# A change to a kernel

A Trainium2 kernel in raw Bass. Each change is traced through the code before it is run; then its result is given, and at the end why.

## The inputs

From the reference program:

~~~python
D_MODEL = 1024
BATCH = 1
SEQ = 256
DEPTH = 1
NORM_EPS = 1e-5
ATT_HEAD_DIM = 128
ATT_HEADS_PER_GROUP = 4
DILATED_GROUPS = ((128, 1), (512, 4), (2048, 16))
N_ATT_GROUPS = len(DILATED_GROUPS)
N_ATT_HEADS = N_ATT_GROUPS * ATT_HEADS_PER_GROUP
ATT_OUT_WIDTH = ATT_HEADS_PER_GROUP * ATT_HEAD_DIM
REL_BUCKETS = 32
REL_MAX_DIST = 2048
RET_HEADS = 4
RET_DK = 128
RET_DV = 256
RET_CHUNK = 128
ROPE_BASE = 10000.0
PROJ_SPLITS = (
    N_ATT_HEADS * ATT_HEAD_DIM, N_ATT_HEADS * ATT_HEAD_DIM, N_ATT_HEADS * ATT_HEAD_DIM,
    RET_HEADS * RET_DK, RET_HEADS * RET_DK,
    RET_HEADS * RET_DV, RET_HEADS * RET_DV,
    D_MODEL, D_MODEL,
)
PROJ_WIDTH = sum(PROJ_SPLITS)
PROJ_OFFSETS = tuple(int(v) for v in np.cumsum(PROJ_SPLITS)[:-1])
N_EXPERTS = 32
TOP_K = 4
D_EXPERT = 1024
SWIGLU_LIMIT = 7.0
SWIGLU_ALPHA = 1.702
MOE_BLOCK = 256
kernel_name = "hybrid_dilated_retention_moe_block"
_drawn_inputs = setup_inputs
def setup_inputs(seed: int = 0) -> dict:
    key = jax.random.key(seed)
    ks = jax.random.split(key, 16)
    D = D_MODEL
    nrm = jax.random.normal
    ret_w = RET_HEADS * RET_DV
    return {
        "x": nrm(ks[0], (BATCH, SEQ, D), jnp.float32),
        "norm_mix_g": 1.0 + 0.02 * nrm(ks[1], (DEPTH, D), jnp.float32),
        "w_in": nrm(ks[2], (DEPTH, D, PROJ_WIDTH), jnp.float32) * D ** -0.5,
        "rel_bias": 0.5 * nrm(ks[3], (REL_BUCKETS, N_ATT_HEADS), jnp.float32),
        "w_att_branch": nrm(ks[4], (DEPTH, ATT_OUT_WIDTH, D), jnp.float32) * ATT_OUT_WIDTH ** -0.5,
        "w_ret_branch": nrm(ks[5], (DEPTH, ret_w, D), jnp.float32) * ret_w ** -0.5,
        "w_out": nrm(ks[6], (DEPTH, D, D), jnp.float32) * D ** -0.5,
        "norm_ffn_g": 1.0 + 0.02 * nrm(ks[7], (DEPTH, D), jnp.float32),
        "w_router": nrm(ks[8], (DEPTH, D, N_EXPERTS), jnp.float32) * D ** -0.5,
        "b_router": 0.01 * nrm(ks[9], (DEPTH, N_EXPERTS), jnp.float32),
        "w1": nrm(ks[10], (DEPTH, N_EXPERTS, D, 2 * D_EXPERT), jnp.float32) * D ** -0.5,
        "b1": 0.01 * nrm(ks[11], (DEPTH, N_EXPERTS, 2 * D_EXPERT), jnp.float32),
        "w2": nrm(ks[12], (DEPTH, N_EXPERTS, D_EXPERT, D), jnp.float32) * D_EXPERT ** -0.5,
        "b2": 0.01 * nrm(ks[13], (DEPTH, N_EXPERTS, D), jnp.float32),
        "norm_final_g": 1.0 + 0.02 * nrm(ks[14], (D,), jnp.float32),
    }
def setup_inputs(seed=0):
    import zlib
    import numpy as np
    out = dict(_drawn_inputs(seed))
    spreads = {}
    factors = {'b1': 8.0, 'b2': 8.0, 'norm_final_g': 2.874}
    for name, (base, spread) in spreads.items():
        noise = np.random.default_rng([zlib.crc32(name.encode()), seed]).standard_normal(out[name].shape)
        drawn = base * np.exp(spread * noise) if base else spread * noise
        out[name] = jnp.asarray(drawn.astype(out[name].dtype))
    for name, factor in factors.items():
        out[name] = (out[name] * factor).astype(out[name].dtype)
    return out
~~~

## The kernel

This version passes the check below. Parts that the changes do not touch are left out, as marked.

~~~python
from contextlib import ExitStack
import numpy as np
import concourse.bass as bass
from concourse import mybir
ALU = mybir.AluOpType
ACT = mybir.ActivationFunctionType
AX = mybir.AxisListType
F32 = mybir.dt.float32
F32R = mybir.dt.float32r
BF16 = mybir.dt.bfloat16
I32 = mybir.dt.int32
U32 = mybir.dt.uint32
P = 128
D = 1024
T = 256
KC = D // P
TT = T // P
EPS = 1e-5
HALF = 512
SLOTS = 4
GROUPS = 3
N_ATT_HEADS = SLOTS * GROUPS
WINDOWS = ((128, 1), (512, 4), (2048, 16))
ATT_SCALE = 128.0 ** -0.5
REL_BUCKETS, REL_MAX_DIST = 32, 2048
MASKED = -1.0e30
RH = 4
DV = 256
N_EXP = 32
TOP_K = 4
F = 1024
CAP = 64
FQ = F // P
LIMIT = 7.0
ALPHA = 1.702
MAX_EXTRA = 16
W1_UNITS = 4
W1_ROWS = KC // W1_UNITS
# ... lines 39 to 44 stand in the diff
N_UNITS = N_EXP * E_UNITS
BIAS_ROWS = 3 * N_EXP
GROUP_COLS = [0, 512, 1024, 1536, 2048, 2560, 4608, 5120,
              3072, 3584, 4096, 5632, 6144, 6656, 7168,
              7680, 8192, 8704, 9216]
N_GROUPS = len(GROUP_COLS)
QK_GROUPS = 8
W_BUFS = 2
UNITS = 4
LAST_UNIT = N_GROUPS * UNITS
BRANCH_UNITS = 12
LAST_BRANCH = LAST_UNIT + BRANCH_UNITS
BRANCH_DONE = [LAST_UNIT + 2, LAST_UNIT + 6, LAST_UNIT + 8, LAST_UNIT + 12]
def host_constants():
    f = np.float32
    p = np.arange(P)
    t = np.arange(T)
    ident = np.eye(P, dtype=f)
    inv = (f(10000.0) ** (-np.arange(0, P, 2, dtype=f) / f(P))).astype(f)
    ang = (t.astype(f)[:, None] * inv[None]).astype(f)
    cos = np.repeat(np.cos(ang).T, 2, axis=0).astype(f)
# ... lines 66 to 70 left out
    before = (p[:, None] < p[None, :]).astype(f)
# ... lines 72 to 88 left out
    return {"c_early": early, "c_lasting": lasting, "c_decay": decay, "c_onehot": onehot,
            "c_mask": mask, "c_item": item, "c_expert": e_of}
def hybrid_block_kernel(nc, x_in, g_mix, w_in, rel_bias, w_att, w_ret, w_out, g_ffn, w_router, b_router,
                        w1, b1, w2, b2, g_final, c_early, c_lasting, c_decay, c_onehot, c_mask, c_item,
                        c_expert, out):
    with ExitStack() as ctx:
        def sb(name, shape, dt=F32):
            return ctx.enter_context(nc.sbuf_tensor(name, shape, dt))
        def sem(name):
            return ctx.enter_context(nc.semaphore(name))
        ps = ctx.enter_context(nc.psum_tensor("ps", [P, 8, HALF], F32))
        psf = ps[:, :, :].rearrange("p b n -> p (b n)")
        def bank(b, n=1):
            return psf[:, b * HALF:(b + n) * HALF]
        w1_ring = sb("w1_ring", [P, KC, 2 * F])
        w1_ring_end = nc.sbuf_base
        w2_ring = sb("w2_ring", [P, FQ, D])
        w1_flat = w1_ring[:, :, :].rearrange("p k n -> p (k n)")
        w2_flat = w2_ring[:, :, :].rearrange("p k n -> p (k n)")
        win = [w1_flat[:, b * KC * HALF:(b + 1) * KC * HALF].rearrange("p (k n) -> p k n", k=KC)
               for b in range(W_BUFS)]
# ... lines 110 to 117 stand in the diff
        mergedT_hi = nc.alloc_sbuf_tensor_at("mergedT_hi", [P, KC, T], F32R, offset=nc.sbuf_base - 4 * 2304)
        x_parts = nc.alloc_sbuf_tensor_at("x_parts", [P, 3 * TT, D], BF16, offset=nc.sbuf_base - 4 * 2304)
        gr = sb("gr", [P, TT, D])
        mergedT_lo = nc.alloc_sbuf_tensor_at("mergedT_lo", [P, KC, T], F32R, offset=nc.sbuf_base - 4 * TT * D)
        attT_hi = sb("attT_hi", [P, SLOTS, T], F32R)
        xb = sb("xb", [P, TT, D])
        hT_apart = (nc.sbuf_base - 4 * TT * D - hT_at) // 4
        hT_both = nc.alloc_sbuf_tensor_at("hT_both", [P, hT_apart + KC * T], F32R, offset=hT_at)
        hT_hi = hT_both[:, 0:KC * T].rearrange("p (k t) -> p k t", k=KC)
        hT_lo = hT_both[:, hT_apart:hT_apart + KC * T].rearrange("p (k t) -> p k t", k=KC)
        behind_xb = nc.alloc_sbuf_tensor_at("behind_xb", [P, UNIT_WORDS], F32, offset=nc.sbuf_base - 4 * UNIT_WORDS)
        gain = sb("gain", [P, D])
        attT_lo = nc.alloc_sbuf_tensor_at("attT_lo", [P, SLOTS, T], F32R, offset=nc.sbuf_base - 4 * D)
        lasting = sb("lasting", [P, 5 * P])
        before_bf = sb("before_bf", [P, P], BF16)
        ones_bf = sb("ones_bf", [P, P], BF16)
        wr_sb = sb("wr_sb", [P, KC, N_EXP])
        br_sb = sb("br_sb", [P, N_EXP])
        item_sb = sb("item_sb", [1, P])
        expert_sb = sb("expert_sb", [P, N_EXP])
        g_col = sb("g_col", [P, KC])
# ... lines 139 to 144 left out
        qk = A_QK[:, 0:8192].rearrange("p (g c t) -> p g c t", g=QK_GROUPS, c=4)
        early = A_QK[:, 8192:8192 + 2 * T]
        cosT, sinT = early[:, 0:T], early[:, T:2 * T]
        xn = A_QK[:, 4096:6144].rearrange("p (t n) -> p t n", t=TT)
        gateA = A_QK[:, 0:2048].rearrange("p (t n) -> p t n", t=TT)
        gateR = A_QK[:, 2048:4096].rearrange("p (t n) -> p t n", t=TT)
        watt = A_QK[:, 6144:10240].rearrange("p (c n) -> p c n", c=4)
# ... lines 152 to 157 left out
        tab_sb = w2_flat[0:N_ATT_HEADS, 7168:7552]
        ptb = A_PT[:, 0:2304].rearrange("p (b g q) -> p b g q", b=2, g=GROUPS)
        toep = w2_flat[:, 0:3072].rearrange("p (h c) -> p h c", h=N_ATT_HEADS)
        decay = w2_flat[:, 3072:4096].rearrange("p (h i) -> p h i", h=RH)
        probs = w2_flat[:, 4096:6400].rearrange("p (b g k) -> p b g k", b=2, g=GROUPS)
        st = w2_flat[:, 6400:7936].rearrange("p (h i) -> p h i", h=RH)
        swapped = [w2_flat[:, 6400 - 1152 * i:7424 - 1152 * i] for i in range(2)]
        merged = gr[:, :, :].rearrange("p a n -> p (a n)").rearrange("p (h t n) -> p h t n", h=2, t=TT)
        wret = w2_flat.rearrange("p (k n) -> p k n", k=KC)
        xT = [A_W[:, 5120 - 1024 * t:6144 - 1024 * t].rearrange("p (k q) -> p k q", k=KC) for t in range(TT)]
        squares = A_W[:, 0:2048].rearrange("p (t d) -> p t d", t=TT)
        junk = w2_flat[:, 0:D]
# ... lines 170 to 201 left out
        bias_f = w2_flat[0:BIAS_ROWS, 4096:7168]
# ... lines 203 to 232 left out
        s_small = sem("router_loaded")
# ... lines 234 to 236 left out
        s_win = [[sem(f"w_in_loaded{b}_{half}") for half in range(2)] for b in range(W_BUFS)]
        s_wh = sem("w_in_high_parts")
        s_wl = sem("w_in_low_parts")
# ... lines 240 to 307 left out
        s_xte1 = sem("second_tile_x_transposed_stored")
        s_lo = sem("residual_low_parts")
        s_bf = sem("bf16_tables_ready")
        class Steps:
            def __init__(self, name):
                self.w1_used = sem(f"{name}_w1_used")
                self.w2_used = sem(f"{name}_w2_used")
                self.sel1 = sem(f"{name}_first_bias_row_chosen")
                self.sel2 = sem(f"{name}_second_bias_row_chosen")
                self.slots = sem(f"{name}_slots_ready")
                self.wslots = sem(f"{name}_gated_slots_ready")
                self.gathered = sem(f"{name}_scales_then_tokens_gathered")
                self.scales = sem(f"{name}_scales_ready")
                self.x = sem(f"{name}_x_stored")
                self.g = sem(f"{name}_gate_clamped")
                self.sig = sem(f"{name}_sigmoid_done")
                self.act = sem(f"{name}_act_ready")
                self.at = sem(f"{name}_act_transposed")
                self.ate = sem(f"{name}_act_transposed_stored")
                self.ye = sem(f"{name}_y_stored")
                self.sw = sem(f"{name}_scatter_transposed")
# ... lines 329 to 337 stand in the diff
        s_extra2 = [sem(f"extra_w2_loaded{u}") for u in range(W2_UNITS)]
        def w1_part(n):
# ... lines 340 to 354 stand in the diff
        HALF_UNITS = 3
        OUT_DONE = LAST_BRANCH + KC - 1
        def w1_number(e, u):
            return u if e == 0 else W1_UNITS + E_UNITS * (e - 1) + u
# ... lines 359 to 372 stand in the diff
            return rows_of(view)[:, :, ::-1]
# ... lines 374 to 382 stand in the diff
        def unit_views(u):
            raw = win[u // UNITS % W_BUFS][:, 2 * (u % UNITS):2 * (u % UNITS) + 2, :]
            return raw, w_parts[:, u % UNITS, 0], w_parts[:, u % UNITS, 1]
        def branch_views(r):
            h, n = divmod(r, UNITS + 2)
            cols = slice(h * HALF, (h + 1) * HALF)
            raw = watt[:, 2 * n:2 * n + 2, cols] if n < 2 else wret[:, 2 * n - 4:2 * n - 2, cols]
            return raw, w_parts[:, r % UNITS, 0], w_parts[:, r % UNITS, 1]
        def wout_views(k):
            parts = w_parts[:, k if k < UNITS else k % 2, :, :, :].rearrange("p m a n -> p m (a n)")
            return wout[:, k, :], parts[:, 0], parts[:, 1]
        block = ctx.enter_context(nc.Block())
        @block.sync
        def _(sp):
            for t in range(TT):
                sp.dma_start(xb[:, t, :], x_in[t * P:(t + 1) * P, :]).then_inc(s_x[t], 16)
            for u in range(UNITS):
                rows = slice(2 * u * P, 2 * (u + 1) * P)
                sp.dma_start(win[0][:, 2 * u:2 * u + 2, :],
                             w_in[rows, GROUP_COLS[0]:GROUP_COLS[0] + HALF].rearrange("(k p) n -> p k n", p=P))\
                    .then_inc(s_quarter[u], 16)
            def load_win(g):
                if g >= W_BUFS:
                    sp.wait_ge(s_wl, UNITS * (g - W_BUFS + 1))
# ... lines 407 to 410 left out
            for g in range(1, 17):
# ... lines 412 to 418 left out
                if g in (9, 10):
                    sp.wait_ge(s_bias, 12)
                    sp.wait_ge(s_tab, 16)
                    sp.wait_ge(s_qk, g - 2)
                    raw = A_QK[:, (g - 3) * 1024:(g - 2) * 1024]
                    for odd in range(2):
                        sp.dma_start(swapped[g - 9][odd::2, :], raw[1 - odd::2, :]).then_inc(s_rotm, 16)
                if g == 2:
                    for part in range(3):
                        rows = slice(part * N_EXP, (part + 1) * N_EXP)
                        sp.dma_start(bias_f[rows, 0:2 * F], b1).then_inc(s_bload, 16)
                        sp.dma_start(bias_f[rows, 2 * F:2 * F + D], b2).then_inc(s_bload, 16)
            sp.wait_ge(s_rs, RH)
            sp.dma_start(watt, w_att.rearrange("(k p) n -> p k n", p=P)).then_inc(s_watt, 16)
            load_win(17)
            sp.wait_ge(s_ro, TT)
            for half in range(2):
                sp.dma_start(wret[:, 4 * half:4 * half + 4, :],
                             w_ret[half * HALF:(half + 1) * HALF, :].rearrange("(k p) n -> p k n", p=P))\
                    .then_inc(s_wret, 16)
# ... lines 439 to 447 stand in the diff
            sp.dma_start(wout[:, 5:8, :], w_out[5 * P:D, :].rearrange("(k p) n -> p k n", p=P)).then_inc(s_woutb, 16)
            sp.wait_ge(s_wl, LAST_BRANCH)
            load_w1(sp, 0, 2, 2)
            load_w1(sp, 0, 3, 3)
            sp.wait_ge(s_wu, LAST_BRANCH)
            load_w1(sp, 1, 0, 4)
            load_w1(sp, 1, 1, 5)
# ... lines 455 to 502 stand in the diff
            n = sp.value_load(list_i[0:1, 0:1], min_val=0, max_val=MAX_EXTRA)
            with sp.If(n > 0):
                with sp.Fori(0, n) as i:
                    sp.wait_ge(s_scattered, i + N_EXP + 1)
                    e = sp.value_load(list_i[0:1, bass.ds(i + 32, 1)], min_val=0, max_val=N_EXP - 1)
                    for u in range(W1_UNITS):
                        sp.dma_start(w1_tile(w1_part(u)), w1_source(e, u)).then_inc(s_extra1[u], 16)
                    for u in range(W2_UNITS):
                        sp.dma_start(w2_tile(w2_part(u)), w2_source(e, u)).then_inc(s_extra2[u], 16)
            for n, (t, h, cols) in enumerate(HALVES):
                sp.wait_ge(s_fin, n + 1)
                sp.dma_start(out[t * P:(t + 1) * P, cols], xb[:, t, cols]).then_inc(s_out, 16)
            sp.wait_ge(s_out, 16 * 2 * TT)
        @block.gpsimd
        def _(pool):
            pool.memset(ones_bf[:, :], 1.0).then_inc(s_const, 1)
            pool.memset(warm, 1.0).then_inc(s_const, 1)
            pool.memset(eps_col, EPS).then_inc(s_const, 1)
            pool.wait_ge(s_last, 16)
            pool.tensor_copy(before_bf[:, :], lasting[:, P:2 * P]).then_inc(s_bf, 1)
            pool.wait_ge(s_bload, 96)
            for c in range(3):
# ... lines 525 to 528 left out
                for part in (1, 2):
                    rows = slice(part * N_EXP, (part + 1) * N_EXP)
                    pool.wait_ge(s_bias, 4 * c + part)
                    pool.tensor_tensor(bias_f[rows, cols], bias_f[rows, cols], bias[rows, cols], ALU.subtract)\
                        .then_inc(s_rest_b, 1)
                    pool.wait_ge(s_rest_b, 3 * c + part)
                    pool.tensor_copy(bias[rows, cols], bias_f[rows, cols]).then_inc(s_bias, 1)
                rows = slice(2 * N_EXP, 3 * N_EXP)
                pool.wait_ge(s_bias, 4 * c + 3)
                pool.tensor_tensor(bias_f[rows, cols], bias_f[rows, cols], bias[rows, cols], ALU.subtract)\
                    .then_inc(s_rest_b, 1)
                pool.wait_ge(s_rest_b, 3 * c + 3)
                pool.tensor_copy(bias[rows, cols], bias_f[rows, cols]).then_inc(s_bias, 1)
# ... lines 542 to 570 left out
        def _(act):
            def store_projection(g):
                b = 2 * (g % 2)
                act.wait_ge(s_wu, UNITS * (g + 1))
                if g == 0:
                    act.activation(turned(A_QK[:, 0:1024]), rows_of(bank(b, 2)), ACT.Copy).then_inc(s_qk, 1)
# ... lines 577 to 587 left out
                else:
                    to = (gateA, gateR)[(g - 15) // 2][:, :, (g - 15) % 2 * HALF:((g - 15) % 2 + 1) * HALF]
                    act.activation(to, ps[:, b:b + 2, :], ACT.Sigmoid).then_inc(s_proje, 1)
            def high(u):
                raw, hi, _ = unit_views(u)
# ... lines 593 to 616 left out
                act.wait_ge(s_ht, b + 1)
                act.wait_ge(s_gcol, 1)
                for c in range(2 * b, 2 * b + 2):
                    last = act.activation(hT_hi[:, c, :], ps[:, 4 + b, (c % 2) * T:(c % 2 + 1) * T], ACT.Copy,
                                          scale=gmix_col[:, c:c + 1])
                last.then_inc(s_hte, 1)
            raw, hi, _ = unit_views(0)
            act.wait_ge(s_quarter[0], 16)
            act.activation(hi[:, 0, :], raw[:, 0, :], ACT.Copy).then_inc(s_w0, 1)
            act.wait_ge(s_ht, 1)
            act.wait_ge(s_gcol, 1)
            act.activation(hT_hi[:, 0, :], ps[:, 4, 0:T], ACT.Copy, scale=gmix_col[:, 0:1]).then_inc(s_w0, 1)
            act.activation(hi[:, 1, :], raw[:, 1, :], ACT.Copy).then_inc(s_wh, 1)
            act.activation(hT_hi[:, 1, :], ps[:, 4, T:2 * T], ACT.Copy, scale=gmix_col[:, 1:2]).then_inc(s_hte, 1)
            act.wait_ge(s_h, 1)
            act.activation(xn[:, 1, HALF:D], xb[:, 1, HALF:D], ACT.Copy, scale=rstd[:, 1:2]).then_inc(s_ha, 1)
            high(1)
            high_tokens(1)
            high(2)
            high_tokens(2)
            high(3)
# ... lines 638 to 651 stand in the diff
            store_and_split(2)
            act.wait_ge(s_tab, 16)
            act.dma_start(toep, bass.AP(scratch.tensor, 0, [[1, P], [384, N_ATT_HEADS], [1, T]])).then_inc(s_toep, 16)
            for g in range(3, 5):
                store_and_split(g)
            def exps(s):
                act.wait_ge(s_max, s + 1)
                act.activation(probs[:, s % 2, :, 0:P], probs[:, s % 2, :, 0:P], ACT.Exp,
                               bias=negmax[:, 2 * s:2 * s + 1], accum_out=denom[:, 2 * s:2 * s + 1]).then_inc(s_exp, 1)
                act.activation(probs[:, s % 2, :, P:384], probs[:, s % 2, :, P:384], ACT.Exp,
                               bias=negmax[:, 2 * s + 1:2 * s + 2],
                               accum_out=denom[:, 2 * s + 1:2 * s + 2]).then_inc(s_exp, 1)
            def store_pt(s):
                for g in range(GROUPS):
                    act.wait_ge(s_pt, GROUPS * s + g + 1)
                    if s >= 2:
                        act.wait_ge(s_pv, s - 1)
                    act.activation(ptb[:, s % 2, g, :], ps[:, 4 + g, 0:384], ACT.Copy).then_inc(s_pte, 1)
            for g in range(5, 10):
                store_and_split(g)
            exps(0)
# ... lines 673 to 690 left out
            def high_branch(r):
                raw, hi, _ = branch_views(r)
                act.wait_ge(*((s_watt, 16) if r % (UNITS + 2) < 2 else (s_wret, 32)))
                act.wait_ge(s_wu, LAST_UNIT + r - UNITS + 1)
                act.activation(hi, raw, ACT.Copy).then_inc(s_wh, 1)
            def high_out(k):
                raw, hi, _ = wout_views(k)
# ... lines 698 to 712 left out
            act.dma_start(gain[:, :], bass.AP(g_final.tensor, 0, [[0, P], [1, D]])).then_inc(s_gain, 16)
# ... lines 714 to 758 left out
            def store_act(s, i):
                act.wait_ge(s.at, i + 1)
# ... lines 761 to 771 left out
            act.wait_ge(main.at, N_EXP)
# ... lines 773 to 789 left out
        def _(pe):
# ... lines 791 to 797 left out
            def keep_busy(count):
                for _ in range(count):
# ... lines 800 to 816 left out
            def tokens_both(k):
                row = hT_both[:, k * T:(k + 1) * T]
                return bass.AP(row.tensor, row.offset, [row.ap[0], [hT_apart, 2], [1, T]])
            def project(g, behind_first_row=None):
# ... lines 821 to 827 left out
                for u in range(UNITS):
                    pe.wait_ge(s_wl, UNITS * g + u + 1)
                    for kk in range(2):
                        k = 2 * u + kk
                        first, last = k == 0, k == KC - 1
                        hi, lo = w_parts[:, u, 0, kk, :], w_parts[:, u, 1, kk, :]
                        if g < 8:
                            for c in range(4):
                                o = ps[:, 2 * b + c, :].rearrange("p (a t) -> p a t", a=2)
                                wh, wl = hi[:, c * P:(c + 1) * P], lo[:, c * P:(c + 1) * P]
                                pe.matmul(o, wh, tokens_both(k), start=first, stop=False, skip_group_check=True)
                                mm = pe.matmul(o[:, 0, :], wl, hT_hi[:, k, :], start=False, stop=last,
                                               skip_group_check=True)
                        else:
                            for t in range(TT):
                                hh, hl = hT_hi[:, k, t * P:(t + 1) * P], hT_lo[:, k, t * P:(t + 1) * P]
                                pe.matmul(bank(b + t), hh, hi, start=first, stop=False)
# ... lines 845 to 849 left out
            def project_first():
                def products(u, w, tokens, opens, closes, rows=range(2)):
                    for kk in rows:
# ... lines 853 to 859 left out
                for u in range(UNITS):
# ... lines 861 to 872 left out
                    pe.wait_ge(s_wl, u + 1)
# ... lines 874 to 951 left out
            def branch_unit(r, first_bank, hi_of, lo_of, k0, n_k):
                pe.wait_ge(s_wl, LAST_UNIT + r + 1)
# ... lines 954 to 987 left out
            def add_out(k, t, half):
                mh, ml = mergedT_hi[:, k, t * P:(t + 1) * P], mergedT_lo[:, k, t * P:(t + 1) * P]
                _, wh, wl = wout_views(k)
# ... lines 991 to 1002 left out
            def logits(t, ks):
                for k in ks:
                    rows = wr_sb[:, k, :].rearrange("p (a e) -> p a e", a=1).broadcast_to([P, 4, N_EXP])
                    mm = pe.matmul(ps[:, t, 0:P].rearrange("p (a e) -> p a e", a=4), xT[t][:, k, :], rows,
                                   start=(k == 0), stop=(k == KC - 1))
                return mm
            def fill(b, count):
                for _ in range(count):
                    pe.matmul(ps[:, b, P:2 * P], ones_bf[:, :], ones_bf[:, :], start=True, stop=True)
            for k in range(KC - 1):
                pe.wait_ge(s_ml, k // 2 + 1)
                pe.wait_ge(s_wl, LAST_BRANCH + k + 1)
# ... lines 1015 to 1024 left out
            pe.wait_ge(s_wl, LAST_BRANCH + KC)
# ... lines 1026 to 1074 left out
            def gather_first():
                pe.wait_ge(main.slots, 1)
                for part, (ready, count) in enumerate(((s_hi, 2 * TT), (s_mid, 2), (s_lo, 2))):
                    pe.wait_ge(ready, count)
# ... lines 1079 to 1086 left out
                        scales.then_inc(main.gathered, 1)
                mm.then_inc(main.gathered, 1)
            def hidden_unit(flat, u, row_done=None):
                tile = w1_tile(flat)
                for j in range(W1_ROWS):
                    k = u * W1_ROWS + j
                    for c in range(4):
                        o = ps[CAP * (c % 2):CAP * (c % 2) + CAP, c // 2, :]
                        mm = pe.matmul(o, XT[:, k, :], tile[:, j, c * HALF:(c + 1) * HALF],
                                       start=(k == 0), stop=(k == KC - 1))
                    if j == 0 and row_done is not None:
                        mm.then_inc(row_done, 1)
                return mm
            def hidden_bias(s, i):
                pe.wait_ge(s.sel1, i + 1)
                for c in range(4):
                    o = ps[CAP * (c % 2):CAP * (c % 2) + CAP, c // 2, :]
                    pe.matmul(o, sel1[0:BIAS_ROWS, :], bias[:, c * HALF:(c + 1) * HALF], start=False, stop=False)
            def hidden(i, first, rounds=0, row_done=None, behind_unit=None):
                if row_done is None:
                    pe.wait_ge(main.x, i + 1)
# ... lines 1108 to 1115 stand in the diff
                    if u == (0 if row_done is None else 2):
                        hidden_bias(main, i)
                    if behind_unit is not None and u == behind_unit[0]:
                        behind_unit[1]()
            def hidden_extra(i):
                pe.wait_ge(extra.x, i + 1)
                for u in range(W1_UNITS):
                    pe.wait_ge(s_extra1[u], i * 16 + 16)
                    hidden_unit(w1_part(u), u).then_inc(extra.w1_used, 1)
                    if u == 0:
                        hidden_bias(extra, i)
            def transpose_act(s, i):
                pe.wait_ge(s.act, i + 1)
                for j in range(4):
                    mm = pe.transpose(ps[:, 2, j * P:(j + 1) * P], act_sb[:, j * P:(j + 1) * P], ident)
                mm.then_inc(s.at, 1)
            def transpose_slots(s, i):
                pe.wait_ge(s.wslots, i + 1)
                for t in range(TT):
                    mm = pe.transpose(ps[:, 2, t * P:(t + 1) * P], s_w[:, t, :], ident)
                mm.then_inc(s.sw, 1)
            def down_bias(s, i):
                pe.wait_ge(s.sel2, i + 1)
                pe.wait_ge(s.ate, i + 1)
                for c in range(2):
                    pe.matmul(ps[CAP * c:CAP * c + CAP, 3, :], sel2[0:BIAS_ROWS, :],
                              bias[:, 2 * F + c * HALF:2 * F + (c + 1) * HALF], start=True, stop=False)
            def down_row(flat, q):
                for c in range(2):
                    lhs = actT[:, (q % 4) * P + (q // 4) * CAP:(q % 4) * P + (q // 4) * CAP + CAP]
                    mm = pe.matmul(ps[CAP * c:CAP * c + CAP, 3, :], lhs,
                                   w2_tile(flat)[:, q % W2_ROWS, c * HALF:(c + 1) * HALF],
                                   start=False, stop=(q == FQ - 1))
                return mm
            def down_unit(flat, u):
                for q in range(u * W2_ROWS, (u + 1) * W2_ROWS):
                    mm = down_row(flat, q)
                return mm
# ... lines 1154 to 1168 stand in the diff
                        hidden_bias(main, N_EXP - 1)
                        pe.wait_ge(main.swe, N_EXP - 1)
                        transpose_act(main, N_EXP - 2)
                        pe.wait_ge(main.ye, N_EXP - 1)
                        scatter_tile(0, sc_w, y_sb)
# ... lines 1174 to 1185 stand in the diff
            def last_row(flat, q):
                for c in range(2):
                    lhs = last_actT[:, (q % 4) * P + (q // 4) * CAP:(q % 4) * P + (q // 4) * CAP + CAP]
                    mm = pe.matmul(ps[CAP * c:CAP * c + CAP, 1, :], lhs,
                                   w2_tile(flat)[:, q % W2_ROWS, c * HALF:(c + 1) * HALF],
                                   start=False, stop=(q == FQ - 1))
                return mm
            def down_last():
                i = N_EXP - 1
                down_bias(main, i - 1)
                down_halves(0, i - 1, 0, down_row)
                transpose_slots(main, i - 1)
                pe.wait_ge(main.act, i + 1)
                for j in range(4):
                    mm = pe.transpose(ps[:, 0, j * P:(j + 1) * P], act_sb[:, j * P:(j + 1) * P], ident)
                mm.then_inc(main.at, 1)
                down_halves(1, i - 1, 1, down_row)
                pe.wait_ge(main.swe, i + 1)
                transpose_slots(main, i)
                pe.wait_ge(main.sel2, i + 1)
                pe.wait_ge(main.ate, i + 1)
                for c in range(2):
# ... lines 1208 to 1214 stand in the diff
                mm.then_inc(s_used, 1)
            def project_down_extra(i):
                down_bias(extra, i)
                for u in range(W2_UNITS):
                    pe.wait_ge(s_extra2[u], i * 16 + 16)
                    down_unit(w2_part(u), u).then_inc(extra.w2_used, 1)
                    if u == 0:
                        transpose_slots(extra, i)
            def scatter_tile(t, weights, y):
                for c in range(2):
                    rows = slice(CAP * c, CAP * c + CAP)
                    mm = pe.matmul(bank(4 + 2 * t + c), weights[rows, t * P:(t + 1) * P], y[rows, :], start=False,
                                   stop=True, skip_group_check=True)
                return mm
            def scatter(s, i):
                pe.wait_ge(s.ye, i + 1)
                pe.wait_ge(s.swe, i + 1)
                for t in range(TT):
                    mm = scatter_tile(t, sc_w, y_sb)
                mm.then_inc(s_scattered, 1)
            def scatter_last():
# ... lines 1236 to 1247 left out
            hidden(0, w1_number(0, 0), row_done=s_wu, behind_unit=(2, second_scales))
# ... lines 1249 to 1253 left out
            with pe.Fori(0, (N_EXP - 2) // TURN) as r:
                rounds = r * (16 * TURN * E_UNITS // RING)
                for k in range(TURN):
                    i = r * TURN + k
# ... lines 1258 to 1260 left out
                    hidden(i + 1, w1_number(k + 1, 0), rounds, behind_unit=(0, transpose_previous))
# ... lines 1262 to 1266 left out
                    project_down(i, w2_number(k, 0), rounds)
# ... lines 1268 to 1280 left out
        def _(dve):
# ... lines 1282 to 1289 left out
            def low(u):
                raw, hi, lo = unit_views(u)
                dve.wait_ge(s_wh, u + 1)
                dve.tensor_tensor(lo, raw, hi.bitcast(F32), ALU.subtract).then_inc(s_wl, 1)
# ... lines 1294 to 1296 left out
            def low_tokens(b):
                dve.wait_ge(s_hte, b + 1)
                for c in range(2 * b, 2 * b + 2):
                    last = dve.scalar_tensor_tensor(hT_lo[:, c, :], ps[:, 4 + b, (c % 2) * T:(c % 2 + 1) * T],
# ... lines 1301 to 1411 left out
            for t in range(TT):
# ... lines 1413 to 1417 left out
                for h in range(RH):
                    n = 4 * t + h
                    last = dve.scalar_tensor_tensor(gr[:, t, h * DV:(h + 1) * DV], ret_head(t, h), mv[:, n, 0:1],
# ... lines 1421 to 1424 left out
            for u in range(17 * UNITS + 2, LAST_UNIT):
                low(u)
            dve.wait_ge(s_small, 80)
            for k in range(KC):
                dve.tensor_scalar(wr_sb[:, k, :], wr_sb[:, k, :], g_col[:, k:k + 1], None, ALU.mult).then_inc(s_wr, 1)
            def low_branch(r):
                raw, hi, lo = branch_views(r)
                dve.wait_ge(s_wh, LAST_UNIT + r + 1)
                dve.tensor_tensor(lo, raw, hi.bitcast(F32), ALU.subtract).then_inc(s_wl, 1)
            def low_out(k):
                raw, hi, lo = wout_views(k)
                dve.wait_ge(s_wh, LAST_BRANCH + k + 1)
                dve.tensor_tensor(lo, raw, hi.bitcast(F32), ALU.subtract).then_inc(s_wl, 1)
# ... lines 1438 to 1522 left out
            def slots(s, i, col):
                for t in range(TT):
                    last = dve.tensor_scalar(s_one[:, t, :], slot_ids[:, 0:CAP], posm[:, t, bass.ds(col, 1)], None,
                                             ALU.is_equal)
                last.then_inc(s.slots, 1)
            def choose_bias(tile, done, col):
                dve.tensor_scalar(tile[0:BIAS_ROWS, :], lasting[0:BIAS_ROWS, 2 * P:2 * P + CAP],
                                  own[0:BIAS_ROWS, bass.ds(col, 1)], None, ALU.mult).then_inc(done, 1)
            gain_of_row = g_col[:, :].rearrange("p (k a) -> p k a", a=1).broadcast_to([P, KC, CAP])
            def store_scales(s, i, scale):
                dve.wait_ge(s.gathered, i * 2 + 1)
                rows = ps[:, 3, 0:CAP].rearrange("p (a s) -> p a s", a=1).broadcast_to([P, KC, CAP])
                dve.tensor_tensor(scale, rows, gain_of_row, ALU.mult).then_inc(s.scales, 1)
# ... lines 1536 to 1542 left out
            for n, rows in enumerate((slice(0, W1_ROWS), slice(W1_ROWS, KC))):
                count = rows.stop - rows.start
                scaled = dve.tensor_tensor(first_scale[:, rows, :], scale_row.broadcast_to([P, count, CAP]),
                                           gain_of_row[:, rows, :], ALU.mult)
# ... lines 1547 to 1552 left out
                dve.tensor_tensor(XT[:, rows, :], bank(2).rearrange("p (k s) -> p k s", k=KC)[:, rows, :],
                                  first_scale[:, rows, :], ALU.mult).then_inc(main.x if n else s_xfirst, 1)
# ... lines 1555 to 1594 left out
            def gated_slots(s, i, col):
                for t in range(TT):
                    last = dve.tensor_scalar(s_w[:, t, :], slot_ids, posm[:, t, bass.ds(col, 1)],
                                             gates[:, t, bass.ds(col, 1)], ALU.is_equal, ALU.mult)
                last.then_inc(s.wslots, 1)
            def hidden_done(i):
                dve.wait_ge(s_used, i * E_UNITS + 2 * W1_UNITS - E_UNITS)
            def down_done(i):
                dve.wait_ge(s_used, i * E_UNITS + W1_UNITS + E_UNITS)
# ... lines 1604 to 1627 left out
            dve.wait_ge(s_used, W1_UNITS)
# ... lines 1629 to 1651 left out
            dve.wait_ge(s_used, N_UNITS)
            dve.tensor_copy(last_y, bank(1)).then_inc(main.ye, 1)
            n = dve.value_load(list_i[0:1, 0:1], min_val=0, max_val=MAX_EXTRA)
            with dve.If(n > 0):
# ... lines 1656 to 1658 left out
                with dve.Fori(0, n) as i:
                    item = dve.value_load(list_i[0:1, bass.ds(i + 16, 1)], min_val=0, max_val=P - 1)
# ... lines 1661 to 1666 left out
                    dve.wait_ge(extra.w1_used, i * W1_UNITS + W1_UNITS)
                    activate(extra, i)
                    store_scatter(extra, i)
                    dve.wait_ge(extra.w2_used, i * W2_UNITS + W2_UNITS)
# ... lines 1671 to 1680 left out
_INS = ["x", "norm_mix_g", "w_in", "rel_bias", "w_att_branch", "w_ret_branch", "w_out", "norm_ffn_g",
        "w_router", "b_router", "w1", "b1", "w2", "b2", "norm_final_g"]
# ... lines 1683 to 1703 left out
~~~

## The check

Each version is built for the chip and then run in the instruction-level simulator with its race detector on. The run must end, and the outputs must be finite and agree with the reference within bounds. A version can fail by a data race, a semaphore race, a deadlock, NaN or inf, wrong values, a read of memory that it has not written, or a refusal by the build. The simulator fills memory that was never written with NaN and refuses most reads of bytes that still belong to an earlier tile. The race detector takes semaphore waits and drains, with what follows from them, as order. Queue order serves between TensorE's matmuls and transposes, except in the row-tile case below; on another engine it does not order a compute instruction's write after an earlier compute instruction's read, whatever the distance. It also counts as data races, when nothing orders them, two engines on one PSUM bank and 32-partition quadrant, reads included; two matmuls from different row tiles of one tiling mode into one bank and quadrant; and two Pool instructions in which different Q7 cores both read or both write the same 16 partitions, the cores being counted from each operand's start partition. A wait on an engine's compute instruction covers its earlier compute instructions. Most reads of SBUF or PSUM bytes last written under another tensor's name are refused, padding included.

## Change 1, to the kernel above

~~~diff
--- before.py
+++ after.py
@@ -39,6 +39,7 @@
 W2_UNITS = 2
 W2_ROWS = FQ // W2_UNITS
 E_UNITS = W1_UNITS + W2_UNITS
+PAIR_ROWS = 2 * W1_ROWS
 UNIT_WORDS = W1_ROWS * 2 * F
 RING = 10
 TURN = 5
@@ -110,8 +111,8 @@
         w_parts = nc.alloc_sbuf_tensor_at("w_parts", [P, UNITS, 2, 2, HALF], F32R, offset=w1_ring_end - 4 * UNITS * 4 * HALF)
         A_QK = sb("A_QK", [P, 8192 + 2048])
         retT_hi = nc.alloc_sbuf_tensor_at("retT_hi", [P, KC, T], F32R, offset=nc.sbuf_base - 4 * 10240 + 4 * 4096)
-        behind_watt = nc.alloc_sbuf_tensor_at("behind_watt", [P, UNIT_WORDS], F32, offset=nc.sbuf_base - 4 * 2048)
         retT_lo = sb("retT_lo", [P, KC, T], F32R)
+        two_behind_qk = nc.alloc_sbuf_tensor_at("two_behind_qk", [P, 2 * UNIT_WORDS], F32, offset=nc.sbuf_base - 4 * 2 * UNIT_WORDS)
         A_W = sb("A_W", [P, 8192])
         hT_at = nc.sbuf_base - 4 * 8192 + 4 * 5120
         A_PT = sb("A_PT", [P, 2304])
@@ -329,9 +330,10 @@
                 self.swe = sem(f"{name}_scatter_stored")
                 self.chain = sem(f"{name}_vector_steps")
         main, extra = Steps("main"), Steps("extra")
-        s_w2half = [sem(f"last_w2_second_half_loaded{n}") for n in range(3)]
+        s_w2half = [sem(f"late_half_unit_loaded{n}") for n in range(6)]
         s_first = sem("first_tile_scattered")
-        s_unit = [sem(f"ring_unit_loaded{j}") for j in range(RING)]
+        s_pair = [sem(f"ring_pair_loaded{j}") for j in range(RING // 2)]
+        s_odd = sem("ring_unit_loaded_behind_xb")
         s_used = sem("ring_units_used")
         s_xfirst = sem("first_rows_of_first_tokens_stored")
         s_extra1 = [sem(f"extra_w1_loaded{u}") for u in range(W1_UNITS)]
@@ -340,15 +342,20 @@
             return w1_flat[:, n * UNIT_WORDS:(n + 1) * UNIT_WORDS]
         def w2_part(n):
             return w2_flat[:, n * UNIT_WORDS:(n + 1) * UNIT_WORDS]
-        ring = [w1_part(1), w1_part(0), w2_part(0), w2_part(1), A_QK[:, UNIT_WORDS:2 * UNIT_WORDS], behind_watt[:, :],
-                A_QK[:, 0:UNIT_WORDS], w1_part(3), w1_part(2), behind_xb[:, :]]
+        ring = [w1_part(0), w1_part(1), w2_part(0), w2_part(1), two_behind_qk[:, 0:UNIT_WORDS],
+                two_behind_qk[:, UNIT_WORDS:2 * UNIT_WORDS], A_QK[:, 0:UNIT_WORDS], behind_xb[:, :], w1_part(2), w1_part(3)]
+        ring_pair = {0: w1_flat[:, 0:2 * UNIT_WORDS], 2: w2_flat[:, 0:2 * UNIT_WORDS], 4: two_behind_qk[:, :],
+                     8: w1_flat[:, 2 * UNIT_WORDS:4 * UNIT_WORDS]}
+        FIRST_PAIR = 26
         def w1_tile(flat):
             return flat.rearrange("p (j n) -> p j n", j=W1_ROWS)
         def w2_tile(flat):
             return flat.rearrange("p (j n) -> p j n", j=W2_ROWS)
         def w1_source(e, u):
-            rows = W1_ROWS * P
-            return w1[bass.ds(e, 1), u * rows:(u + 1) * rows, :].rearrange("e (p j) n -> p (e j) n", j=W1_ROWS)
+            return w1_both(e, u)[:, u % 2 * W1_ROWS:(u % 2 + 1) * W1_ROWS, :]
+        def w1_both(e, u):
+            rows = PAIR_ROWS * P
+            return w1[bass.ds(e, 1), u // 2 * rows:(u // 2 + 1) * rows, :].rearrange("e (p j) n -> p (e j) n", j=PAIR_ROWS)
         def w2_source(e, u):
             rows = W2_ROWS * P
             return w2[bass.ds(e, 1), u * rows:(u + 1) * rows, :].rearrange("e (p j) n -> p (e j) n", j=W2_ROWS)
@@ -359,14 +366,37 @@
         def w2_number(e, u):
             return W1_UNITS + E_UNITS * e + W1_UNITS + u if e < N_EXP - 1 else N_UNITS - W2_UNITS + u
         def place(n):
-            in_halves = n >= RING and n % RING < HALF_UNITS
-            return ring[n % RING], s_unit[n % RING], 16 * (n // RING + 1 + in_halves)
+            at = n % RING
+            if at == RING - 3:
+                return ring[at], s_odd, 16 * (n // RING + 1), 1
+            if at == RING - 4:
+                return ring[at], s_pair[at // 2], 16 * (n // RING + 1), 1
+            halves = (2, 1, 0, 0, 0)[at // 2] if n >= RING else 0
+            return ring[at], s_pair[at // 2], 32 * (n // RING + 1) + 16 * halves, 2
         def load_w1(sp, e, u, n):
-            flat, landed, _ = place(n)
+            flat, landed, _, _ = place(n)
             sp.dma_start(w1_tile(flat), w1_source(e, u)).then_inc(landed, 16)
         def load_w2(sp, e, u, n):
-            flat, landed, _ = place(n)
+            flat, landed, _, _ = place(n)
             sp.dma_start(w2_tile(flat), w2_source(e, u)).then_inc(landed, 16)
+        def load_expert_w1(sp, e, i, used):
+            for u in range(0, W1_UNITS, 2):
+                n = w1_number(i, u)
+                if n >= FIRST_PAIR and n % RING in ring_pair:
+                    to, source = ring_pair[n % RING].rearrange("p (j n) -> p j n", j=PAIR_ROWS), w1_both(e, u)
+                    sp.wait_ge(s_used, used + n + 1 - RING + 1)
+                    for odd in range(2):
+                        sp.dma_start(to[odd::2], source[odd::2]).then_inc(s_pair[n % RING // 2], 16)
+                    continue
+                for one in range(2):
+                    if n + one >= RING + HALF_UNITS:
+                        sp.wait_ge(s_used, used + n + one - RING + 1)
+                        load_w1(sp, e, u + one, n + one)
+        def load_expert_w2(sp, e, i, used):
+            n = w2_number(i, 0)
+            for u in range(W2_UNITS):
+                sp.wait_ge(s_used, used + n + u - RING + 1)
+                load_w2(sp, e, u, n + u)
         def rows_of(view):
             return view.rearrange("p (b q) -> p b q", q=P)
         def turned(view):
@@ -374,9 +404,9 @@
         def query_key_rows(g):
             return A_QK[:, g * 1024:(g + 1) * 1024].rearrange("p (c a q) -> p c a q", c=4, q=P)
         def by_unit_row(view):
-            return view.rearrange("q (u p j) -> q u j p", p=P, j=W1_ROWS)
+            return view.rearrange("q (u p j) -> q u j p", p=P, j=PAIR_ROWS)
         def in_unit_rows(view):
-            return view.rearrange("q (u j p) -> q u j p", p=P, j=W1_ROWS)
+            return view.rearrange("q (u j p) -> q u j p", p=P, j=PAIR_ROWS)
         def x_part(part, t):
             return x_parts[:, (0, 1, 2, 4, 5, 3)[2 * part + t], :]
         HALVES = [(t, h, slice(h * HALF, (h + 1) * HALF)) for t in range(TT) for h in range(2)]
@@ -439,9 +469,9 @@
             load_win(18)
             sp.dma_start(wout[:, 0:5, :], w_out[0:5 * P, :].rearrange("(k p) n -> p k n", p=P)).then_inc(s_wouta, 16)
             sp.wait_ge(s_wl, UNITS * 18)
+            load_w1(sp, 0, 1, 1)
+            sp.wait_ge(s_wl, LAST_UNIT)
             load_w1(sp, 0, 0, 0)
-            sp.wait_ge(s_wl, LAST_UNIT)
-            load_w1(sp, 0, 1, 1)
             sp.wait_ge(s_wu, LAST_UNIT)
             for t in range(TT):
                 sp.dma_start(xb[:, t, :], x_in[t * P:(t + 1) * P, :]).then_inc(s_x[t], 16)
@@ -455,48 +485,33 @@
             sp.wait_ge(s_mg, 2)
             load_w1(sp, 1, 2, 6)
             sp.wait_ge(s_wu, LAST_BRANCH + UNITS)
-            load_w1(sp, 1, 3, 7)
+            load_w2(sp, 0, 1, 9)
             sp.wait_ge(s_wo, 3)
             load_w2(sp, 0, 0, 8)
             sp.wait_ge(s_x2, 2 * TT)
-            load_w2(sp, 0, 1, 9)
+            load_w1(sp, 1, 3, 7)
             for u in range(HALF_UNITS):
                 sp.wait_ge(s_wu, OUT_DONE + u + 1)
-                sp.dma_start(w1_tile(ring[u])[:, 0, :], w1_source(2, u)[:, 0, :]).then_inc(s_unit[u], 16)
+                sp.dma_start(w1_tile(ring[u])[:, 0, :], w1_source(2, u)[:, 0, :]).then_inc(s_pair[u // 2], 16)
                 sp.wait_ge(s_used, u + 1)
-                sp.dma_start(w1_tile(ring[u])[:, 1, :], w1_source(2, u)[:, 1, :]).then_inc(s_unit[u], 16)
+                sp.dma_start(w1_tile(ring[u])[:, 1, :], w1_source(2, u)[:, 1, :]).then_inc(s_pair[u // 2], 16)
             for i in range(1, TURN):
-                for u in range(HALF_UNITS if i == 1 else 0, W1_UNITS):
-                    n = w1_number(i + 1, u)
-                    sp.wait_ge(s_used, n - RING + 1)
-                    load_w1(sp, i + 1, u, n)
-                for u in range(W2_UNITS):
-                    n = w2_number(i, u)
-                    sp.wait_ge(s_used, n - RING + 1)
-                    load_w2(sp, i, u, n)
+                load_expert_w1(sp, i + 1, i + 1, 0)
+                load_expert_w2(sp, i, i, 0)
             with sp.Fori(1, (N_EXP - 2) // TURN) as r:
                 for i in range(TURN):
-                    for u in range(W1_UNITS):
-                        n = w1_number(i + 1, u)
-                        sp.wait_ge(s_used, r * (TURN * E_UNITS) + n - RING + 1)
-                        load_w1(sp, r * TURN + i + 1, u, n)
-                    for u in range(W2_UNITS):
-                        n = w2_number(i, u)
-                        sp.wait_ge(s_used, r * (TURN * E_UNITS) + n - RING + 1)
-                        load_w2(sp, r * TURN + i, u, n)
-            for u in range(W1_UNITS):
-                n = w1_number(N_EXP - 1, u)
-                sp.wait_ge(s_used, n - RING + 1)
-                load_w1(sp, N_EXP - 1, u, n)
+                    load_expert_w1(sp, r * TURN + i + 1, TURN + i + 1, (r - 1) * (TURN * E_UNITS))
+                    load_expert_w2(sp, r * TURN + i, TURN + i, (r - 1) * (TURN * E_UNITS))
+            load_expert_w1(sp, N_EXP - 1, N_EXP - 1, 0)
             for n, (e, u) in enumerate(((N_EXP - 2, 0), (N_EXP - 2, 1), (N_EXP - 1, 0))):
                 sp.wait_ge(s_used, w2_number(e, u) - RING + 1)
-                flat, landed, _ = place(w2_number(e, u))
+                flat = ring[w2_number(e, u) % RING]
                 for h in range(2):
                     rows = slice(h * W2_ROWS // 2, (h + 1) * W2_ROWS // 2)
-                    sp.dma_start(w2_tile(flat)[:, rows, :], w2_source(e, u)[:, rows, :]).then_inc(s_w2half[n] if h else landed, 16)
+                    sp.dma_start(w2_tile(flat)[:, rows, :], w2_source(e, u)[:, rows, :]).then_inc(s_w2half[2 * n + h], 16)
             sp.wait_ge(s_used, N_UNITS - 1 - RING + 1)
             for j in range(W2_ROWS):
-                flat, _, _ = place(N_UNITS - 1)
+                flat = ring[(N_UNITS - 1) % RING]
                 sp.dma_start(w2_tile(flat)[:, j, :], w2_source(N_EXP - 1, 1)[:, j, :]).then_inc(s_quarter[j], 16)
             sp.wait_ge(s_used, N_UNITS)
             sp.wait_ge(s_table, 1)
@@ -638,14 +653,14 @@
             high_tokens(3)
             store_and_split(0)
             act.dma_start(decay, c_decay.rearrange("p (h i) -> p h i", h=RH)).then_inc(s_decay, 16)
-            act.dma_start(wr_sb[:, :, :].rearrange("p (u j) e -> p u j e", j=W1_ROWS),
-                          w_router.rearrange("(u p j) e -> p u j e", p=P, j=W1_ROWS)).then_inc(s_small, 16)
+            act.dma_start(wr_sb[:, :, :].rearrange("p (u j) e -> p u j e", j=PAIR_ROWS),
+                          w_router.rearrange("(u p j) e -> p u j e", p=P, j=PAIR_ROWS)).then_inc(s_small, 16)
             act.dma_start(br_sb[:, :], bass.AP(b_router.tensor, 0, [[0, P], [1, N_EXP]])).then_inc(s_small, 16)
             act.dma_start(item_sb[:, :], c_item).then_inc(s_small, 16)
             act.dma_start(expert_sb[:, :], c_expert).then_inc(s_small, 16)
             with nc.allow_non_contiguous_dma(reason="1024 words, off the critical path"):
-                act.dma_start(g_col[:, :].rearrange("p (u j) -> p u j", j=W1_ROWS),
-                              g_ffn.rearrange("(u p j) -> p u j", p=P, j=W1_ROWS)).then_inc(s_small, 16)
+                act.dma_start(g_col[:, :].rearrange("p (u j) -> p u j", j=PAIR_ROWS),
+                              g_ffn.rearrange("(u p j) -> p u j", p=P, j=PAIR_ROWS)).then_inc(s_small, 16)
             store_and_split(1)
             act.wait_ge(s_tabd, 1)
             act.dma_start(scratch, tab_sb).then_inc(s_tab, 16)
@@ -1108,8 +1123,8 @@
                 else:
                     pe.wait_ge(s_xfirst, 1)
                 for u in range(W1_UNITS):
-                    flat, landed, count = place(first + u)
-                    pe.wait_ge(landed, rounds + count)
+                    flat, landed, count, loads = place(first + u)
+                    pe.wait_ge(landed, loads * rounds + count)
                     if u == 1 and row_done is not None:
                         pe.wait_ge(main.x, i + 1)
                     hidden_unit(flat, u, row_done if u < HALF_UNITS else None).then_inc(s_used, 1)
@@ -1154,15 +1169,15 @@
             def project_down(i, first, rounds=0):
                 down_bias(main, i)
                 for u in range(W2_UNITS):
-                    flat, landed, count = place(first + u)
-                    pe.wait_ge(landed, rounds + count)
+                    flat, landed, count, loads = place(first + u)
+                    pe.wait_ge(landed, loads * rounds + count)
                     down_unit(flat, u).then_inc(s_used, 1)
                     if u == 0:
                         transpose_slots(main, i)
             def hidden_last():
                 pe.wait_ge(main.x, N_EXP)
                 for u in range(W1_UNITS):
-                    flat, landed, count = place(w1_number(N_EXP - 1, u))
+                    flat, landed, count, _ = place(w1_number(N_EXP - 1, u))
                     pe.wait_ge(landed, count)
                     hidden_unit(flat, u).then_inc(s_used, 1)
                     if u == 0:
@@ -1174,12 +1189,12 @@
                     if u == 1:
                         scatter_tile(1, sc_w, y_sb).then_inc(s_scattered, 1)
             def down_halves(n, e, u, row):
-                flat, landed, count = place(w2_number(e, u))
+                flat = ring[w2_number(e, u) % RING]
                 for h in range(2):
                     if n == 2 and h == 1:
                         pe.wait_ge(main.ye, N_EXP)
                         scatter_tile(1, sc_w, y_sb).then_inc(s_scattered, 1)
-                    pe.wait_ge(*((s_w2half[n], 16) if h else (landed, count)))
+                    pe.wait_ge(s_w2half[2 * n + h], 16)
                     for j in range(h * W2_ROWS // 2, (h + 1) * W2_ROWS // 2):
                         mm = row(flat, u * W2_ROWS + j)
                 mm.then_inc(s_used, 1)
@@ -1208,7 +1223,7 @@
                     pe.matmul(ps[CAP * c:CAP * c + CAP, 1, :], sel2[0:BIAS_ROWS, :],
                               bias[:, 2 * F + c * HALF:2 * F + (c + 1) * HALF], start=True, stop=False)
                 down_halves(2, i, 0, last_row)
-                flat, _, _ = place(w2_number(i, 1))
+                flat = ring[w2_number(i, 1) % RING]
                 for j in range(W2_ROWS):
                     pe.wait_ge(s_quarter[j], 32)
                     mm = last_row(flat, W2_ROWS + j)
~~~

### Trace

1. The diff, in its order.
- `PAIR_ROWS = 4` is added.
- `behind_watt` goes and `two_behind_qk` (8192 words) comes after `retT_lo`.
- `s_w2half` grows to 6; `s_unit` (10) becomes `s_pair` (5) and `s_odd`.
- `ring` is reordered, `ring_pair` and `FIRST_PAIR` are added, and `w1_source` takes rows out of `w1_both`.
- `place` returns new counts and a loads factor; `load_expert_w1` and `load_expert_w2` are added.
- `by_unit_row`, `in_unit_rows`, `wr_sb` and `g_col` take j=4.
- The SP preload order, half loads, main loop and tail change.
- PE waits use `loads * rounds + count`; the tail uses `s_w2half[2 * n + h]`.

2. Memory of `two_behind_qk`. A_QK has 10240 words and `retT_lo` 2048, together 12288. The new tensor ends there, so it starts at A_QK word 4096. Slot 4 is A_QK[4096:8192] and slot 5 is A_QK[8192:10240] plus `retT_lo`. Those are the old extents of slots 4 and 5. Both are written by DMA and read by PE through `ring[4]`, `ring[5]` or `ring_pair[4]`, all one name. The loads of units 4 and 5 still follow `sp.wait_ge(s_wu, LAST_BRANCH)`. No bytes are added to SBUF.

3. Ring positions against the first loads. `w1_part(1)` is win[1], last used by group 17; `w1_part(0)` is win[0], last used by group 18. Unit 1 goes to part 1 after `s_wl` 72 and unit 0 to part 0 after 76, which fits. Part 3 is w_parts units 2 and 3. It was filled after `s_wu, LAST_BRANCH + UNITS`, and now unit 9 goes there at the same wait. Unit 8 stays in part 2 after `s_wo` 3. Unit 7 now goes behind xb after `s_x2`, where unit 9 went. Every location keeps its guard.

4. Does the expert's row order stay consistent? `w1_both` gives row 512*(u//2)+4p+jj, and unit u takes jj = 2*(u%2)+j. PE uses k = 2u+j, so the row is 512*(k//4)+4p+k%4. `by_unit_row`, the router load and `g_col` now use (u p j) with j=4, giving the same map. A half row of 512 columns still divides, into u=1. The callers of the two view helpers are in lines left out. What is printed agrees, including `gain_of_row`, which is indexed by k.

5. Unit numbers. Expert 1 has w1 4..7, and w2 of expert 0 is 8,9. Expert 2 has 10..13, and w2 of expert 1 is 14,15. Expert 5 has 28..31, w2 of expert 4 is 32,33, and expert 6 has 34..37. Expert 31 has 184..187; w2 of 30 is 188,189 and of 31 is 190,191. Every number with u even is even, so u=0 and u=2 start on an even slot and its neighbour holds the odd unit.

6. Counts on `s_pair[0]`. Units 0 and 1 give 32, the halves of 10 give 64 and those of 11 give 96. `place(10)` and `place(11)` return 32*2+32 = 96. Unit 20 returns 128, which two more loads reach. On `s_pair[1]`, units 2 and 3 give 32, the halves of 12 add 32 and whole unit 13 adds 16: 80, and `place(12)` returns 64+16. Slots 4, 5, 8 and 9 return 32, then 64. Slots 6 and 7 own a semaphore each, with 16 per round. A low constant would let a half-landed pair through, but none is low.

7. Can the shared semaphore be met by other increments? PE waits 32 for unit 0, which takes all loads of units 0 and 1. Only after that does the first matmul row raise `s_wu`, letting half of unit 10 add 16. The second wait for 32, at unit 1, is already satisfied by increments PE has seen. Likewise unit 20 is loaded after `s_used` 11, when PE has passed 96. The Trainium skill's DMA page warns that DMAs in flight on one semaphore can fill each other's counts. Here each count demands every DMA issued so far on that semaphore, and later ones need PE past its first such wait.

8. Pair loads. `n >= 26` first holds for w1 at 28, slot 8: `ring_pair[8]` is parts 2 and 3. The wait is `s_used` >= 28+1-10+1 = 20, so units 18 and 19 are consumed. n=30 goes to w1_flat[0:8192] at `s_used` 22. n=36 is slot 6, not in `ring_pair`, so two single loads at 27 and 28. n=42 fills w2_flat[0:8192]. The two DMAs take partitions odd::2 of the same pattern, 16 each, 32 in all, equal to two single loads. Rows jj 0,1 land in the even slot and 2,3 in the odd one. The partition step is in dim 0, as `swapped[g - 9][odd::2, :]` also has.

9. SP loop. Static i=1..4 loads experts 2..5. For expert 2 the guard `n + one >= 13` drops 10, 11 and 12, sent in halves, and sends 13 after `s_used` 4. Loop r=1..5 loads experts 5r+i+1, i.e. 6..30, using numbers 34.. plus (r-1)*30; r=1, i=0 gives 34 and w2 38. At r=5, i=4, the number is 58+120 = 178 for expert 30, matching 4+6*29. w2 of expert 29 is 8+174 = 182, matching 62+120. Then expert 31: 184 as a pair into slots 4,5, and 186, 187 single.

10. Deadlock through pair waits. PE at unit 10 needs unit 11's second half, which waits `s_used` 2, already reached. In general the even unit n needs load n+1, which waits `s_used` n-8, while PE stands at n. Unit 8 needs 9, preloaded. SP loads in number order afterwards, so no load sits behind one that needs a later unit.

11. PE rounds. `rounds` is r*48 and grows by 96 with loads 2, three rounds of 32. Numbers in the body run 4..33. Slots 0..3 only appear there with n>=10, so their half correction holds in later turns too. At r=5 unit 178 (body 28) waits 480+32*3 = 576, and 18 rounds of 32 give 576. `hidden_last` waits 32*19 = 608 on slot 4, and 16*19 on slots 6 and 7. `loads * rounds` puts an int on the left of a register value; the printed lines show only the reverse order, and nothing printed says it is refused.

12. Tail. Units 188, 189 and 190 use `s_w2half[0..5]`, written and waited with the same 2n+h. Their loads wait `s_used` 179, 180 and 181. Unit 191 keeps `s_quarter[j]` at 32. Each new semaphore gets one DMA. The total falls by one: 13 before, 12 now.

13. Forecast. No fault survives. The riskiest access is the paired write into two slots, closed by `sp.wait_ge(s_used, used + n + 1 - RING + 1)`, and its read by the 32-per-round count. Residual risk lies in unseen callers of the view helpers and in the builder's expression and slice forms. The version should pass.

Verdict before the run: it passes the check (chance of passing: 85 in 100).

### Result

The version passed the check. It also gave the right result on a Trainium2 chip.

## Why change 1 passed

A near version read memory that it had not written, or went out of bounds:

~~~text
RuntimeError: Attempt to read data for sbuf tensor A_QK (id: 9) accessed memory that's potentially conflicting with
  - two_behind_qk_52 (line 116, 
~~~

From that version to this one:

~~~diff
--- before.py
+++ after.py
@@ -112,5 +112,4 @@
         A_QK = sb("A_QK", [P, 8192 + 2048])
         retT_hi = nc.alloc_sbuf_tensor_at("retT_hi", [P, KC, T], F32R, offset=nc.sbuf_base - 4 * 10240 + 4 * 4096)
-        behind_watt = nc.alloc_sbuf_tensor_at("behind_watt", [P, UNIT_WORDS], F32, offset=nc.sbuf_base - 4 * 2048)
         retT_lo = sb("retT_lo", [P, KC, T], F32R)
         two_behind_qk = nc.alloc_sbuf_tensor_at("two_behind_qk", [P, 2 * UNIT_WORDS], F32, offset=nc.sbuf_base - 4 * 2 * UNIT_WORDS)
@@ -344,6 +343,6 @@
         def w2_part(n):
             return w2_flat[:, n * UNIT_WORDS:(n + 1) * UNIT_WORDS]
-        ring = [w1_part(0), w1_part(1), w2_part(0), w2_part(1), A_QK[:, UNIT_WORDS:2 * UNIT_WORDS], behind_watt[:, :],
-                A_QK[:, 0:UNIT_WORDS], behind_xb[:, :], w1_part(2), w1_part(3)]
+        ring = [w1_part(0), w1_part(1), w2_part(0), w2_part(1), two_behind_qk[:, 0:UNIT_WORDS],
+                two_behind_qk[:, UNIT_WORDS:2 * UNIT_WORDS], A_QK[:, 0:UNIT_WORDS], behind_xb[:, :], w1_part(2), w1_part(3)]
         ring_pair = {0: w1_flat[:, 0:2 * UNIT_WORDS], 2: w2_flat[:, 0:2 * UNIT_WORDS], 4: two_behind_qk[:, :],
                      8: w1_flat[:, 2 * UNIT_WORDS:4 * UNIT_WORDS]}
~~~

The easiest place to break was slots 4 and 5, which `load_expert_w1` now fills with one pattern while the PE reads each slot alone. The check refuses most reads of bytes last written under another tensor's name. The passing version takes `ring[4]`, `ring[5]` and `ring_pair[4]` all from `two_behind_qk`. That tensor ends where `retT_lo` ends, so it covers A_QK words 4096 to 10240 and `retT_lo`, the same bytes as before.

The near version had the same `ring_pair[4]`, but read slot 4 as `A_QK[:, UNIT_WORDS:2 * UNIT_WORDS]` and slot 5 as `behind_watt[:, :]`. The message names a read of `A_QK` in conflict with `two_behind_qk`. The first pair written there is unit 34 (`n >= FIRST_PAIR`, slot 4), so the refused read is likely the `hidden_unit` matmul on unit 34. Units 4, 14 and 24, loaded singly through `ring[4]`, kept the A_QK name on both sides.

The bytes were the same either way; the rule comes from the check and the message. Timing is held separately: the pair waits for `used + n + 1 - RING + 1`, and at a pair's first unit the PE waits for every increment so far issued on the pair's semaphore.

The trace in hindsight. The forecast was right. Step 2 decided it: it placed `two_behind_qk` at A_QK word 4096 and noted that write and read are "all one name". Steps 6, 7, 8 and 11 closed the counts; recounted, `place(11)` gives 96, unit 28 waits for 20 and unit 178 for 576. Step 4 rested on left-out callers of the view helpers and step 11 left open `loads * rounds`; the pass settles both for the build and the simulator, along with the slice forms doubted in step 13.

To carry over. When a change lets one DMA fill two buffer slots that are read singly, check that the combined view and each single view come from the same tensor name, as well as covering the same bytes.
